# A change to a kernel

A Trainium2 kernel in raw Bass. Each change is traced through the code before it is run; then its result is given, and at the end why.

## The inputs

From the reference program:

~~~python
D_MODEL = 1024
BATCH = 1
SEQ = 1024
DEPTH = 2
DEC_BATCH = 8
DEC_SEQ = 8
PAST_LEN = 1024
PAGE_SIZE = 128
HEAD_DIM = 64
N_HEADS_A = 8
N_HEADS_B = 4
DIL_PAIRS = ((128, 1), (512, 4), (2048, 16))
WIN_MAX = 2048
Q_BLOCK = 128
ROPE_THETA = 500000.0
ROPE_DIM = HEAD_DIM // 4
A_W = N_HEADS_A * HEAD_DIM
B_W = N_HEADS_B * 2 * HEAD_DIM
D_IN = 3 * A_W + 3 * B_W
D_MIX = A_W + B_W
SPLITS = [A_W, 2 * A_W, 3 * A_W, 3 * A_W + B_W, 3 * A_W + 2 * B_W]
POOL_WINDOWS = (2, 4, 8, 16)
POOL_MAX = 16
POOL_STATE = POOL_MAX - 1
POOL_GROUP = D_MODEL // len(POOL_WINDOWS)
D_FF = -(-8 * D_MODEL // (3 * 256)) * 256
N_AB_LAYERS = (DEPTH + 1) // 2
N_POOL_LAYERS = DEPTH // 2
RMS_EPS = 1e-6
SUBLN_EPS = 1e-5
NEG = -1e30
kernel_name = 'hybrid_dilated_diff_pool_decoder_step'
_drawn_inputs = setup_inputs
def setup_inputs(seed: int = 0) -> dict:
    key = jax.random.key(seed)
    ks = jax.random.split(key, 24)
    f32 = jnp.float32
    n_pages = PAST_LEN // PAGE_SIZE
    n_phys = (5 * DEC_BATCH * n_pages + 3) // 4
    win = min(WIN_MAX, PAST_LEN)
    def nrm(k, shape, scale=1.0):
        return jax.random.normal(k, shape, f32) * scale
    perm = jax.random.permutation(ks[7], n_phys)[: DEC_BATCH * n_pages]
    page_table = perm.reshape(DEC_BATCH, n_pages).astype(jnp.int32)
    return {
        'x_prompt': nrm(ks[0], (BATCH, SEQ, D_MODEL)),
        'x_sample': nrm(ks[1], (DEC_BATCH, DEC_SEQ, D_MODEL)),
        'cache_k_b': nrm(ks[2], (N_AB_LAYERS, n_phys, PAGE_SIZE, N_HEADS_B, 2 * HEAD_DIM)),
        'cache_v_b': nrm(ks[3], (N_AB_LAYERS, n_phys, PAGE_SIZE, N_HEADS_B, 2 * HEAD_DIM)),
        'cache_win_k_a': nrm(ks[4], (N_AB_LAYERS, DEC_BATCH, win, N_HEADS_A, HEAD_DIM)),
        'cache_win_v_a': nrm(ks[5], (N_AB_LAYERS, DEC_BATCH, win, N_HEADS_A, HEAD_DIM)),
        'state_pool': nrm(ks[6], (N_POOL_LAYERS, DEC_BATCH, POOL_STATE, D_MODEL)),
        'page_table': page_table,
        'ln_mix': 1.0 + nrm(ks[8], (DEPTH, D_MODEL), 0.05),
        'ln_ffn': 1.0 + nrm(ks[9], (DEPTH, D_MODEL), 0.05),
        'ln_final': 1.0 + nrm(ks[10], (D_MODEL,), 0.05),
        'w_in': nrm(ks[11], (N_AB_LAYERS, D_MODEL, D_IN), D_MODEL ** -0.5),
        'w_out': nrm(ks[12], (N_AB_LAYERS, D_MIX, D_MODEL), D_MIX ** -0.5),
        'lambda_q1': nrm(ks[13], (N_AB_LAYERS, HEAD_DIM), 0.1),
        'lambda_k1': nrm(ks[14], (N_AB_LAYERS, HEAD_DIM), 0.1),
        'lambda_q2': nrm(ks[15], (N_AB_LAYERS, HEAD_DIM), 0.1),
        'lambda_k2': nrm(ks[16], (N_AB_LAYERS, HEAD_DIM), 0.1),
        'subln_g': 1.0 + nrm(ks[17], (N_AB_LAYERS, 2 * HEAD_DIM), 0.05),
        'pool_w': nrm(ks[18], (N_POOL_LAYERS, len(POOL_WINDOWS), POOL_GROUP, POOL_GROUP), POOL_GROUP ** -0.5),
        'pool_scale': 0.5 + nrm(ks[19], (N_POOL_LAYERS, D_MODEL), 0.05),
        'w_gate': nrm(ks[20], (DEPTH, D_MODEL, D_FF), D_MODEL ** -0.5),
        'w_up': nrm(ks[21], (DEPTH, D_MODEL, D_FF), D_MODEL ** -0.5),
        'w_down': nrm(ks[22], (DEPTH, D_FF, D_MODEL), D_FF ** -0.5),
    }
def setup_inputs(seed=0):
    import zlib
    import numpy as np
    out = dict(_drawn_inputs(seed))
    spreads = {}
    factors = {}
    for name, (base, spread) in spreads.items():
        noise = np.random.default_rng([zlib.crc32(name.encode()), seed]).standard_normal(out[name].shape)
        drawn = base * np.exp(spread * noise) if base else spread * noise
        out[name] = jnp.asarray(drawn.astype(out[name].dtype))
    for name, factor in factors.items():
        out[name] = (out[name] * factor).astype(out[name].dtype)
    return out
~~~

## The kernel

This version passes the check below. Parts that the changes do not touch are left out, as marked.

~~~python
from contextlib import ExitStack
import numpy as np
import concourse.bass as bass
from concourse import mybir
F32 = mybir.dt.float32
F32R = mybir.dt.float32r
I32 = mybir.dt.int32
ALU = mybir.AluOpType
ACT = mybir.ActivationFunctionType
AX = mybir.AxisListType
P = 128
D = 1024
KD = D // P
S = 1024
DB, T = 8, 8
NS = DB * T
# ... lines 17 to 20 left out
CH = ((0, 384), (384, 384), (768, 320))
NC = len(CH)
CW = 384
PAST = 1024
# ... lines 25 to 70 left out
    main, head, before, state, rows = [], [], [], [], []
# ... lines 72 to 81 left out
def build_step(nc, d):
    st = ExitStack()
    with st:
# ... lines 85 to 91 left out
        ident = persistent("ident", [P, P])
        ones = persistent("ones", [P, P])
        gains = persistent("gains", [P, 49])
        small = persistent("small", [P, 24])
# ... lines 96 to 120 left out
        toks = placed("toks", rest + 88064, [NS, 6, 512])
# ... lines 122 to 131 left out
        qblk = placed("qblk", q + 34816, [P, 2, DB, 4, 32])
        qcur = placed("qcur", q + 43008, [P, 2, 4, 32])
        knT = placed("knT", q + 44032, [P, 2, 4, NS])
        dmask = placed("dmask", q + 46080, [P, 2, PAST + NS])
        dnew = placed("dnew", q + 54784, [P, 2, 120])
        comb = placed("comb", q + 55744, [P, 3, 32])
# ... lines 138 to 166 left out
        ps = st.enter_context(nc.psum_tensor("ps", [P, 8, 512], F32))
        qs_dram = nc.dram_tensor("q_rows", [2, S, 512], F32, kind="Internal").ap()
        def sem(name):
            return st.enter_context(nc.semaphore(name))
        consts = d["consts"]
        def const(name, rows=P):
            o, n = OFF[name]
            return consts[0:rows, o:o + n]
# ... lines 175 to 206 left out
        proj_done = sem("proj_done")
        proj_rows = sem("proj_rows")
        rotary_products = sem("rotary_products")
        rows_rotated = sem("rows_rotated")
# ... lines 211 to 222 left out
        dec_tables_loaded = sem("dec_tables_loaded")
# ... lines 224 to 227 left out
        dec_q_zeroed = sem("dec_q_zeroed")
        dec_qk_turned = sem("dec_qk_turned")
        dec_qk_ready = sem("dec_qk_ready")
        dec_k_turned = sem("dec_k_turned")
        dec_k_odd = sem("dec_k_odd")
        dec_k_even = sem("dec_k_even")
        dec_q_current = sem("dec_q_current")
# ... lines 235 to 238 left out
        dec_recip = sem("dec_recip")
        dec_weights = sem("dec_weights")
        dec_p_turned = sem("dec_p_turned")
        dec_p_ready = sem("dec_p_ready")
        dec_values_done = sem("dec_values_done")
        dec_rows_out = sem("dec_rows_out")
# ... lines 245 to 250 stand in the diff
        v_loaded = [sem(f"v_loaded{i}") for i in range(2)]
        qk_ready = [sem("q_ready"), sem("k_ready")]
        scores_done = sem("scores_done")
        scores_masked = sem("scores_masked")
        exps_ready = sem("exps_ready")
        second_recip = sem("second_recip")
# ... lines 257 to 304 left out
        def unit_src(kind, layer, b):
            if kind == "out":
                return d["w_out"][0].rearrange("(k p) n -> p k n", p=P)[:, :, b * 256:(b + 1) * 256]
            if kind == "gate":
                return d["w_gate"][layer].rearrange("(k p) n -> p k n", p=P)[:, :, bass.ts(b, 256)]
            if kind == "up":
                return d["w_up"][layer].rearrange("(k p) n -> p k n", p=P)[:, :, bass.ts(b, 256)]
# ... lines 312 to 331 left out
        def gate_up_part(n, first):
            return (n % 2, n // 2) if first else divmod(n, NC)
# ... lines 334 to 407 left out
        def prompt_dve(dve):
            tt, ts, stt = dve.tensor_tensor, dve.tensor_scalar, dve.scalar_tensor_tensor
            def masked(u):
# ... lines 411 to 414 left out
                for s in range(2):
                    bank = score_bank(i, s)
                    dve.memset(small[:, 12 + 2 * (u % 2) + s:13 + 2 * (u % 2) + s], 0.0)
                    dve.tensor_tensor_reduce(sm[:, u % 4, s, 0:n], ps[:, bank:bank + 1 + i // 4].rearrange("p a n -> p (a n)")[:, 0:n],
                                             pmask[:, mix, S - n:S], 1.0, 3.0e38, ALU.add, ALU.min, pstat[:, u % 4, s, 0:1]).then_inc(scores_masked, 1)
            def weights(u):
                pair, mix, i, n = unit_at(u)
                for s in range(2):
                    st_ = pstat[:, u % 4, s]
                    dve.wait_ge(exps_ready, 2 * u + s + 1)
                    if mix and s:
                        dve.reciprocal(st_[:, 1:2], st_[:, 2:3]).then_inc(second_recip, 1)
                        dve.wait_ge(second_recip, u - 31)
                        ts(st_[:, 3:4], st_[:, 1:2], small[:, 6:7], None, ALU.mult).then_inc(weight_ready, 1)
                    else:
                        dve.reciprocal(st_[:, 3:4], st_[:, 2:3]).then_inc(weight_ready, 1)
            def combine(u):
                pair, mix, i, n = unit_at(u)
                if mix:
                    dve.wait_ge(weight_ready, 2 * u + 2)
                    dve.wait_ge(probs_ready, 64 + u - 31)
                    first = sm[:, u % 4, 0, 0:n]
                    stt(first, sm[:, u % 4, 1, 0:n], pstat[:, u % 4, 1, 3:4], first, ALU.mult, ALU.add).then_inc(probs_combined, 1)
# ... lines 438 to 479 left out
        def unit_high(act, n, slot, dst):
            act.wait_ge(unit_loaded[slot], raw_count(n, slot))
            act.activation(dst[:, 0], raw_of(n, slot), ACT.Copy).then_inc(unit_hi, 1)
        def unit_low(dve, n, slot, dst):
            dve.wait_ge(unit_hi, n + 1)
            dve.tensor_tensor(dst[:, 1], raw_of(n, slot), dst[:, 0].bitcast(F32), ALU.subtract).then_inc(unit_lo, 1)
# ... lines 486 to 488 left out
        def head_scale(dve, w):
            _, _, src, _ = head_chunk(w)
            dve.wait_ge(head_spread, w + 1)
            dve.scalar_tensor_tensor(src, src, small[:, 7:8], ps[:, spread_bank(w)], ALU.mult, ALU.mult).then_inc(head_scaled, 1)
# ... lines 493 to 504 left out
        def head_sums(pe, w):
            src, ready = squares_of(w)
            pe.wait_ge(head_squares_ready, ready)
            for t in range(4):
                q_ = pe.matmul(ps[:, 0, 4 * w + t:4 * w + t + 1], src[:, t * P:(t + 1) * P], ones[:, 0:1], start=True, stop=True)
            if w % 4 == 3:
                q_.then_inc(head_squares_summed, 1)
        def head_broadcast(pe, w):
# ... lines 513 to 517 left out
            for t in range(4):
                q_ = pe.matmul(ps[:, spread_bank(w), t * P:(t + 1) * P], ones[:], diag[:, 4 * (w % 2) + t], start=True, stop=True)
            q_.then_inc(head_spread, 1)
        def prompt_act(act):
# ... lines 522 to 541 left out
            def out(pair, g):
# ... lines 543 to 546 left out
                dst = ob[:, j, g * 512:(g + 1) * 512] if mix else xn[:, j, 0, g * 512:(g + 1) * 512]
                act.activation(dst, ps[:, 6 + g], ACT.Copy).then_inc(outputs_hi, 1)
# ... lines 549 to 570 left out
            act.activation(srms[:], ps[:, 3, 0:256], ACT.Sqrt, bias=small[:, 9:10], scale=1.0 / P).then_inc(sample_root, 1)
# ... lines 572 to 578 left out
        def prompt_pe(pe):
# ... lines 580 to 583 left out
            def turn_qk(pair, r):
# ... lines 585 to 589 left out
                for i in range(4):
                    q_ = pe.transpose(ps[:, 4 + t % 2, i * P:(i + 1) * P], qkv[:, pair % 2, part, 4 * half + i], ident[:])
                q_.then_inc(probs_turned, 1)
            def score_pieces(u):
                return [(c0, s) for c0 in range(0, unit_at(u)[3], 512) for s in range(2)]
            def scores(u, pieces):
# ... lines 596 to 604 left out
                for c0, s in pieces:
                    w = min(512, n - c0)
                    rows = head_rows(s)
                    q_ = mm(ps[:, score_bank(i, s) + c0 // 512, 0:w], qk[rows, pair % 2, 0, i * P:(i + 1) * P],
                            qk[rows, pair % 2, 1, c0:c0 + w], start=True, stop=True)
                if pieces[-1] == score_pieces(u)[-1]:
                    q_.then_inc(scores_done, 1)
            def turn_p(u, groups):
# ... lines 613 to 615 left out
                for s, k0, cnt in groups:
# ... lines 617 to 620 left out
                    for k in range(k0, k0 + cnt):
                        q_ = pe.transpose(ps[:, 4 + t % 2, (k - k0) * P:(k - k0 + 1) * P], sm[:, u % 4, s, k * P:(k + 1) * P], ident[:])
                    q_.then_inc(probs_turned, 1)
            def values(u):
# ... lines 625 to 635 left out
                for kt in range(i + 1):
                    for s in range(1 if mix else 2):
                        rows = slice(0, P) if mix else head_rows(s)
                        q_ = mm(ps[rows, 6 + g, (i % 4) * P:(i % 4 + 1) * P], qkv[:, pair % 2, 2, kt, rows], pT[:, u % 2, s, kt],
                                start=(kt == 0), stop=(kt == i))
                q_.then_inc(values_done, 1)
            for r in range(4):
                turn_qk(0, r)
            for step in range(UNITS + VALUE_LAG):
# ... lines 645 to 650 left out
                if 0 <= step - TURN_LAG < UNITS:
                    u = step - TURN_LAG
                    groups = turn_groups(u)
                    first = 1 if unit_at(u)[1] else 2
                    turn_p(u, groups[:first])
                    scores(step, pieces[2:])
                    if groups[first:]:
                        turn_p(u, groups[first:])
# ... lines 659 to 663 left out
                    pe.wait_ge(sample_squares_ready, 1)
                    pe.matmul(ps[:, 3, 0:256], ones[:], ssq[:], start=True, stop=True).then_inc(sample_squares_summed, 1)
                    head_sums(pe, 3)
                if step >= UNITS + 2:
                    head_broadcast(pe, step - UNITS - 2)
                if 0 <= step - VALUE_LAG < UNITS:
                    values(step - VALUE_LAG)
# ... lines 671 to 677 stand in the diff
        def _(sp):
            w_in = d["w_in"][0].rearrange("(k p) n -> p k n", p=P)
            def input_load(i):
                n = input_rows(i)
                if i >= 4:
                    sp.wait_ge(input_transposed, i - 3)
# ... lines 684 to 692 left out
            sp.dma_start(ident[:], const("ident")).then_inc(ident_loaded, 16)
# ... lines 694 to 699 left out
            sp.dma_start(cs[:], const("cs").rearrange("p (i c) -> p i c", i=9)).then_inc(rotary_loaded, 16)
# ... lines 701 to 711 left out
            def load_pages(pages, raw, name, s):
                for j, page in enumerate(pages):
                    sp.dma_start(raw[1][:, j], d[name][0, bass.ds(page, 1)].rearrange("a p h n -> p (a h n)")).then_inc(s[1], 16)
            def page_numbers(b):
                return [sp.value_load(ptab[0:1, bass.ds(b * NPAGE + j, 1)], min_val=0, max_val=NPHYS - 1) for j in range(NPAGE)]
            sp.dma_start(ptab[:], d["page_table"].rearrange("b n -> (b n)").rearrange("(a n) -> a n", a=1)).then_inc(page_table_loaded, 16)
            sp.wait_ge(proj_done, 45)
            load_window(0, kraw, "cache_win_k_a", dec_k_loaded)
# ... lines 720 to 730 stand in the diff
            sp.reg_mov(turned, 8)
            sp.reg_mov(used, 0)
            sp.wait_ge(dec_k_turned, 8)
            load_window(1, kraw, "cache_win_k_a", dec_k_loaded)
            with sp.Fori(0, DB - 2) as b:
                pages = page_numbers(b + 1)
# ... lines 737 to 760 left out
            for pair in range(8):
# ... lines 762 to 770 left out
                if pair == 0:
                    for m, name in enumerate(("maskA", "maskB")):
                        sp.dma_start(pmask[:, m], const(name)).then_inc(mask_loaded, 16)
# ... lines 774 to 810 left out
            for i in range(9):
                n = P if i < 8 else NS
                sp.wait_ge(out_rows_ready, i + 1)
                dst = d["o_y_p"][0, i * P:(i + 1) * P] if i < 8 else d["o_y_s"].rearrange("b t n -> (b t) n")
                sp.dma_start(dst, yrow[0:n, i % 3]).then_inc(out_stored[i % 3], 16)
# ... lines 816 to 818 left out
        def _(pool):
            for g in range(6):
                rot = ROPE0.get(g)
                for i in range(8):
                    t = g * 8 + i
                    if rot is None:
                        pool.wait_ge(proj_rows, g * 9 + i + 1)
                    else:
                        pool.wait_ge(rows_rotated, rot + i + 1)
                    dst = (qs_dram[g // 3, i * P:(i + 1) * P] if g % 3 == 0 else
# ... lines 829 to 834 stand in the diff
                    pool.wait_ge(rows_rotated, rot + 9)
                if g in (4, 5):
                    dst = d["o_kb_s" if g == 4 else "o_vb_s"][0].rearrange("b t h n -> (b t) (h n)")
                    pool.dma_start(dst, toks[:, g]).then_inc(sample_rows_stored, 16)
                if g in (1, 2):
                    dst = d["o_wk_s" if g == 1 else "o_wv_s"][0].rearrange("b t h n -> b t (h n)")
                    for b in range(DB):
                        pool.dma_start(dst[b, PAST - T:PAST], toks[b * T:(b + 1) * T, g]).then_inc(sample_rows_stored, 16)
            pool.wait_ge(sample_rows_stored, 16 * (2 + 2 * DB))
            def move_window(b):
                for src, dst in (("cache_win_k_a", "o_wk_s"), ("cache_win_v_a", "o_wv_s")):
                    a, o = (d[n][0, bass.ds(b, 1)].rearrange("a t h n -> (a t) (h n)") for n in (src, dst))
                    pool.dma_start(o[0:PAST - T], a[T:PAST]).then_inc(windows_moved, 16)
            for u in range(UNITS):
# ... lines 849 to 852 left out
                for s in range(1 if mix else 2):
                    pool.wait_ge(weight_ready, 2 * u + s + 1)
                    buf = sm[:, u % 4, s, 0:n]
                    pool.tensor_tensor(buf, buf, pstat[:, u % 4, s, 3:4].to_broadcast([P, n]), ALU.mult).then_inc(probs_ready, 1)
            for w in range(8):
# ... lines 858 to 860 left out
                for t in range(4):
                    r = pool.tensor_tensor(diag[:, 4 * (w % 2) + t], ident[:],
                                           obstat[:, 1, 4 * w + t:4 * w + t + 1].to_broadcast([P, P]), ALU.mult)
                r.then_inc(head_diags, 1)
            pool.wait_ge(windows_moved, 32 * DB)
            pool.dma_start(d["o_pl_s"][0][:, 0:STATE - T], d["state_pool"][0][:, T:STATE]).then_inc(state_stored, 16)
            pool.wait_ge(bands_loaded, 32)
            for i in range(9):
                rows = Y(i).rearrange("p (k n) -> p k n", n=P)
                n = P if i < 8 else NS
                pool.wait_ge(rows_scaled, i + 1)
                pool.tensor_tensor(rows, rows, pool_gain()[0:n], ALU.mult).then_inc(rows_ready, 1)
            pool.wait_ge(rows_ready, 9)
            pool.dma_start(d["o_pl_p"][0, 0], Y(7)[P - STATE:P]).then_inc(state_stored, 16)
            for b in range(DB):
                pool.dma_start(d["o_pl_s"][0, b, STATE - T:STATE], Y(8)[b * T:(b + 1) * T]).then_inc(state_stored, 16)
            pool.wait_ge(state_stored, 160)
        @block.scalar
        def _(act):
            def input_square(i):
# ... lines 881 to 886 left out
                act.activation(xstat[0:n, i, 1:2], xstat[0:n, i, 0:1], ACT.Sqrt, bias=small[0:n, 8:9], scale=1.0 / D).then_inc(input_rooted, 1)
# ... lines 888 to 895 left out
            def proj_hi(m):
                g, half = divmod(m, 2)
                act.wait_ge(proj_w_loaded[m % 2], 16 * (m // 2 + 1))
                if g >= 2:
                    act.wait_ge(proj_done, 9 * (g - 1))
                act.activation(wp[:, g % 2, 0, 4 * half:4 * half + 4], wpraw[:, m % 2], ACT.Copy).then_inc(proj_w_hi, 1)
            def proj_out(m):
                g, i = divmod(m, 9)
                act.wait_ge(proj_done, m + 1)
                if i < 8:
# ... lines 906 to 908 left out
                    act.activation(tok[:, t % 3], ps[:, proj_bank(m)], ACT.Copy).then_inc(proj_rows, 1)
                else:
                    act.activation(toks[:, g], ps[0:NS, proj_bank(m)], ACT.Copy).then_inc(proj_rows, 1)
# ... lines 912 to 925 left out
            act.activation(small[0:1, 2:4], small[0:1, 0:2], ACT.Exp).then_inc(lambda_exps, 1)
# ... lines 927 to 937 left out
            def dec_evac(tr):
                for j in range(0, 8, 2):
                    act.wait_ge(dec_k_turned, tr + j + 1)
                    act.activation(dkT[:, :, j * P:(j + 1) * P], TK(j), ACT.Copy).then_inc(dec_k_even, 1)
            def out_rows(dd):
                act.wait_ge(dec_values_done, dd + 1)
# ... lines 944 to 948 left out
            def dec_act(b, m, last=False):
                dd = b * 2 + m
                first = isinstance(dd, int) and dd == 0
                act.wait_ge(dec_negmax, dd + 1)
# ... lines 953 to 956 left out
                if not last:
                    act.wait_ge(dec_scores_done, dd + 1)
# ... lines 959 to 997 left out
            def hidden(layer, b, par):
                g0 = b * GU_PER + FFN_G[layer]
                first = isinstance(b, int) and b == 0
                act.wait_ge(group_done, FFN_A[layer] if first else b * ADD_PER + (FFN_A[layer] - ADD_PER))
# ... lines 1002 to 1120 left out
            for i in range(9):
                n = P if i < 8 else NS
# ... lines 1123 to 1125 left out
                act.activation(ystat[0:n, i, 1:2], ystat[0:n, i, 0:1], ACT.Sqrt, bias=small[0:n, 8:9],
                               scale=1.0 / D).then_inc(out_roots, 1)
        @block.vector
        def _(dve):
            tt, ts, stt = dve.tensor_tensor, dve.tensor_scalar, dve.scalar_tensor_tensor
            dve.memset(ones[:], 1.0).then_inc(fills_done, 1)
            dve.memset(small[:, 8:9], 1e-6).then_inc(fills_done, 1)
            dve.memset(small[:, 9:10], 1e-5).then_inc(fills_done, 1)
            def input_scale(i):
# ... lines 1135 to 1138 left out
                stt(xrow[0:n, i % 2], xin[0:n, i % 4], xstat[0:n, i, 2:3], first_gain[0:n], ALU.mult, ALU.mult).then_inc(input_scaled, 1)
# ... lines 1140 to 1149 left out
            def rotate(g, i):
                n = P if i < 8 else NS
                rows = tok[:, (g * 8 + i) % 3] if i < 8 else toks[:, g]
# ... lines 1153 to 1156 left out
                dve.wait_ge(proj_rows, g * 9 + i + 1)
                tt(co, r16, cs[0:n, i:i + 1, 0:16].to_broadcast([n, 8, 16]), ALU.mult).then_inc(rotary_products, 1)
                tt(si, r16, cs[0:n, i:i + 1, 16:32].to_broadcast([n, 8, 16]), ALU.mult).then_inc(rotary_products, 1)
                dve.wait_ge(rotary_products, 2 * c + 2)
                tt(r16[:, :, 0:8], co[:, :, 0:8], si[:, :, 8:16], ALU.subtract)
                tt(r16[:, :, 8:16], co[:, :, 8:16], si[:, :, 0:8], ALU.add).then_inc(rows_rotated, 1)
# ... lines 1163 to 1175 left out
            for j in range(2):
                dve.tensor_tensor_reduce(lamtmp[:, j], lamrow[:, 2 * j], lamrow[:, 2 * j + 1], 1.0, 0.0, ALU.mult, ALU.add,
                                         small[0:1, j:j + 1]).then_inc(lambda_dots, 1)
# ... lines 1179 to 1183 left out
            tt(small[0:1, 10:11], small[0:1, 2:3], small[0:1, 3:4], ALU.subtract).then_inc(small_ready, 1)
            dve.wait_ge(small_ready, 1)
            ts(small[0:1, 4:5], small[0:1, 10:11], LAM0, None, ALU.add).then_inc(small_ready, 1)
# ... lines 1187 to 1189 left out
            dve.tensor_copy(small[:, 5:6], ps[:, 2, 0:1]).then_inc(small_ready, 1)
            ts(small[:, 6:7], ps[:, 2, 0:1], -1.0, None, ALU.mult).then_inc(small_ready, 1)
            dve.wait_ge(gains_ready, 1)
            ts(small[:, 7:8], gains[:, 48:49], 1.0 - LAM0, None, ALU.mult).then_inc(small_ready, 1)
            dve.wait_ge(small_ready, 5)
            rotate(0, 8)
            proj_lo(4)
            proj_lo(5)
            for g in range(1, 6):
                for i in range(9 if g in ROPE0 else 0):
                    rotate(g, i)
# ... lines 1201 to 1223 stand in the diff
                    dve.tensor_copy(dkT[:, :, j * P:(j + 1) * P], TK(j)).then_inc(dec_k_odd, 1)
# ... lines 1225 to 1231 stand in the diff
                dve.wait_ge(dec_masked, dd + 1)
                ts(dstat[:, m, 1:2], dstat[:, m, 0:1], -0.125, None, ALU.mult).then_inc(dec_negmax, 1)
                if not final:
                    next_q(b + 1, m)
                if not (final and m):
                    dec_evac(dd * 8 + 8)
                dve.wait_ge(dec_exps, dd + 1)
                dve.reciprocal(dstat[:, m, 3:4], dstat[:, m, 2:3]).then_inc(dec_recip, 1)
                dve.wait_ge(dec_recip, dd + 1)
                mix_w = (dmix[:, 1, 0:32], comb[:, 2]) if m else (dmix[:, 0], comb[:, 0:2].rearrange("p a n -> p (a n)"))
                ts(*mix_w, dstat[:, m, 3:4], None, ALU.mult).then_inc(dec_weights, 1)
# ... lines 1243 to 1251 stand in the diff
            dec_dve(DB - 1, 0, True)
            dec_dve(DB - 1, 1, True)
            prompt_dve(dve)
            dve.wait_ge(attn_hi, 1)
            tt(xn[:, 0:4, 1, S:NT], osam[:, 0], xn[:, 0:4, 0, S:NT].bitcast(F32), ALU.subtract).then_inc(attn_lo, 1)
            for w in range(5):
# ... lines 1258 to 1261 left out
            def lo(n, slot, dst):
                unit_low(dve, n, slot, dst)
            def chunk_fold(r, c, k):
# ... lines 1265 to 1270 left out
                tt(sums[:, c0:c0 + cn], sums[:, c0:c0 + cn], sq_[:, fold % 2, 0:cn], ALU.add).then_inc(squares_added, 1)
# ... lines 1272 to 1276 left out
            def chunk_piece(r, f):
# ... lines 1278 to 1284 left out
                stt(pieces[:, f % 4, 0:cn], x[:, k, c0:c0 + cn], gains[:, GAIN[r] + k:GAIN[r] + k + 1], sums[:, c0:c0 + cn],
                    ALU.mult, ALU.mult).then_inc(norm_pieces, 1)
# ... lines 1287 to 1305 left out
            stt(samples, samples, small[:, 7:8], srms[:], ALU.mult, ALU.mult).then_inc(sample_scaled, 1)
# ... lines 1307 to 1309 left out
            def add(a, idx, k, c, scale=None):
                c0, cn = CH[c]
                dst = x[:, k, c0:c0 + cn]
                dve.wait_ge(group_done, a + 1)
                if scale is None:
                    tt(dst, ps[:, 4 + idx % 4, 0:cn], dst, ALU.add).then_inc(group_added, 1)
                else:
                    stt(dst, ps[:, 4 + idx % 4, 0:cn], scale, dst, ALU.mult, ALU.add).then_inc(group_added, 1)
            def hidden(layer, b, par):
                g0 = b * GU_PER + FFN_G[layer]
                first = isinstance(b, int) and b == 0
                for n in range(GU_PER + 1):
                    if n < GU_PER:
                        dve.wait_ge(silu_ready, g0 + (n + 1))
                        if not (first and layer == 0 and n < 2):
                            dve.wait_ge(hidden_lo, g0 + (n - 1))
                        cn = CH[gate_up_part(n, first)[1]][1]
                        tt(act_h[:, n % 2, 0:cn], act_s[:, n % 2, 0:cn], ps[:, 2 * (n % 2) + 1, 0:cn], ALU.mult).then_inc(hidden_ready, 1)
                    if n >= 1:
                        j, c = gate_up_part(n - 1, first)
# ... lines 1330 to 1333 left out
                    if n == 3 and not first:
                        ffn_lo(layer, b - 1, "down", 1 - par)
                    if n == 1 and first and layer == 1:
                        chunk_rest(3, 2)
            def adds(layer, b, splits=()):
                for idx in range(ADD_PER):
                    add(b * ADD_PER + (FFN_A[layer] + idx), idx, *divmod(idx, NC))
# ... lines 1341 to 1449 left out
            def out_row(i):
                n = P if i < 8 else NS
# ... lines 1452 to 1456 left out
                stt(yrow[0:n, i % 3], R2(i % 2, n), ystat[0:n, i, 2:3], final_gain[0:n], ALU.mult, ALU.mult).then_inc(out_rows_ready, 1)
            dve.wait_ge(final_gain_loaded, 16)
            for idx in range(ADD_PER):
                c, k = divmod(idx, KD)
                add(LAST_A + idx, idx, k, c)
# ... lines 1462 to 1466 left out
        def _(pe):
            mm = pe.matmul
            def product(out, pairs, last=None):
                n = len(pairs)
                for i, (w, m) in enumerate(pairs):
                    for q_, (a, b_) in enumerate(((1, 0), (0, 1), (0, 0))):
                        r = mm(out, w(a), m(b_), start=(i == 0 and q_ == 0), stop=(i == n - 1 and q_ == 2))
                return r
            def turn_input(i):
# ... lines 1476 to 1479 left out
                for k in range(KD):
                    r = pe.transpose(T2(0, n)[:, k], xin[0:n, i % 4, k * P:(k + 1) * P], ident[0:n, 0:n])
                r.then_inc(input_transposed, 1)
            def turn_scaled(i):
# ... lines 1484 to 1487 left out
                for k in range(KD):
                    r = pe.transpose(T2(1, n)[:, k], xrow[0:n, i % 2, k * P:(k + 1) * P], ident[0:n, 0:n])
                r.then_inc(scaled_turned, 1)
            def first_projection(i):
                n = input_rows(i)
                pe.wait_ge(scaled_lo, i + 1)
                if i >= 4:
                    pe.wait_ge(proj_rows, i - 3)
                for k in range(KD):
                    if i == 0 and k % 4 == 0:
                        pe.wait_ge(proj_w_lo, k // 4 + 1)
                    for q_, (a, b_) in enumerate(((1, 0), (0, 1), (0, 0))):
                        r = mm(ps[0:n, proj_bank(i)], xn[:, k, a, i * P:i * P + n], wp[:, 0, b_, k], start=(k == 0 and q_ == 0),
                               stop=(k == KD - 1 and q_ == 2))
                r.then_inc(proj_done, 1)
# ... lines 1503 to 1510 left out
            pe.transpose(ps[:, 3, 0:49], grow[:], ident[0:49, 0:49]).then_inc(gains_transposed, 1)
# ... lines 1512 to 1514 left out
            mm(ps[:, 2, 0:1], ones[0:1, :], small[0:1, 4:5], start=True, stop=True).then_inc(lambda_broadcast, 1)
# ... lines 1516 to 1520 left out
            for g in range(1, 6):
                pe.wait_ge(proj_w_lo, 2 * g + 2)
                for i in range(9):
                    n = P if i < 8 else NS
                    m = g * 9 + i
                    pe.wait_ge(proj_rows, max(m - 7, 9) if m >= 12 else m - 7)
                    if m in (10, 11):
# ... lines 1528 to 1534 stand in the diff
                    for jp in range(4):
                        q_ = pe.transpose(ps[:, 2 * m + a, 64 * jp:64 * jp + 64], toks[:, 3 * m + a, jp * P:(jp + 1) * P], ident[0:NS, 0:NS])
                    q_.then_inc(dec_qk_turned, 1)
            def dec_transposes(b, m):
                dd = b * 2 + m
# ... lines 1540 to 1547 stand in the diff
            def dec_scores(b, m):
                dd = b * 2 + m
                pe.wait_ge(dec_q_current, dd + 1)
                pe.wait_ge(dec_k_even, dd * 4 + 4)
                pe.wait_ge(dec_k_odd, dd * 4 + 4)
                if not (isinstance(dd, int) and dd == 0):
                    pe.wait_ge(dec_masked, dd)
                for a in range(3):
                    for jp in range(4):
# ... lines 1557 to 1567 stand in the diff
            def dec_values(b, m):
                dd = b * 2 + m
                pe.wait_ge(dec_p_ready, dd + 1)
                pe.wait_ge(dec_rows_out, dd)
                pe.wait_ge(dec_v_loaded[m], (b + 1) * (128 if m else 16))
                for j in range(9):
                    for jp in range(4):
                        rows, cols = slice(32 * jp, 32 * jp + 32), slice(jp * P, (jp + 1) * P)
                        w, v = ((dpT[:, m, j, rows], vraw[m][:, j, cols]) if j < 8 else
                                (dpT[0:NS, m, 8, rows], toks[:, 3 * m + 2, cols]))
                        q_ = mm(ps[rows, 3, 0:P], w, v, start=(j == 0), stop=(j == 8))
                q_.then_inc(dec_values_done, 1)
            def dec_combine(dd, m):
                pe.wait_ge(dec_rows_out, dd + 1)
                pe.wait_ge(dec_weights, dd + 1)
                if m:
                    mm(ps[:, 3, 256:288], dom[:], dmix[:, 1, 0:32], start=True, stop=True).then_inc(dec_combined, 1)
                else:
                    for hf in range(2):
                        h64 = slice(64 * hf, 64 * hf + 64)
                        q_ = mm(ps[h64, 3, 256:288], dom[:, h64], dmix[:, 0, 32 * hf:32 * hf + 32], start=True, stop=True)
                    q_.then_inc(dec_combined, 1)
            def dec_step(b, m, last=False):
                dd = b * 2 + m
                nxt = (b + 1, 0) if m else (b, 1)
                if not last:
# ... lines 1594 to 1603 stand in the diff
            dec_step(0, 1)
            with pe.Fori(1, DB - 1) as b:
                dec_step(b, 0)
                dec_step(b, 1)
            dec_step(DB - 1, 0)
            dec_step(DB - 1, 1, True)
            dec_combine(2 * DB - 1, 1)
# ... lines 1611 to 1618 left out
            def first_out_group():
# ... lines 1620 to 1622 left out
                for k in range(KD):
                    if k >= HEADS:
                        pe.wait_ge(attn_lo, k - HEADS + 2)
                    for q_, (a, b_) in enumerate(((1, 0), (0, 1), (0, 0))):
                        r = mm(ps[:, 4, 0:cn], ws[0][:, a, k * 256:k * 256 + P], xn[:, k, b_, c0:c0 + cn], start=(k == 0 and q_ == 0),
                               stop=(k == KD - 1 and q_ == 2))
# ... lines 1629 to 1652 left out
            def hidden(layer, b):
                g0 = b * GU_PER + FFN_G[layer]
                first = isinstance(b, int) and b == 0
                pe.wait_ge(unit_lo, unit_of(layer, "gate" if first else "up", b) + 1)
                for n in range(GU_PER):
                    j, c = gate_up_part(n, first)
                    if first and j == 0:
                        f0 = HL0[1 + 2 * layer] + 8 * (c + 1)
                        pe.wait_ge(norm_lo, f0)
                    if not (first and layer == 0 and n < 2):
                        pe.wait_ge(hidden_ready, g0 + (n - 1))
                    elif n == 0:
                        pe.wait_ge(roots_ready, 2)
                    if first and layer == 1 and n == 0:
                        pe.wait_ge(roots_ready, 5)
                    for a_ in range(2):
                        if first and n == 0 and a_:
                            chunk_sum(1 + 2 * layer, 2)
                        if first and n == 0 and a_:
                            pe.wait_ge(unit_lo, unit_of(layer, "up", 0) + 1)
                        q_ = product(ps[:, 2 * (n % 2) + a_, 0:CH[c][1]],
                                     [(lambda a, k=k: ws[a_][:, a, k * 256 + j * P:k * 256 + j * P + P], moving(k, c)) for k in range(KD)])
                    q_.then_inc(gate_up_done, 1)
            def turn_rows(i):
                n = P if i < 8 else NS
# ... lines 1678 to 1680 left out
                for k in range(KD):
                    q_ = pe.transpose(R2(i % 2, n)[:, k * P:(k + 1) * P], x[:, k, i * P:i * P + n], ident[:])
                q_.then_inc(rows_turned, 1)
            def turn_out(i):
                n = P if i < 8 else NS
# ... lines 1686 to 1688 left out
                for k in range(KD):
                    q_ = pe.transpose(R2(i % 2, n)[:, k * P:(k + 1) * P], x[:, k, i * P:i * P + n], ident[:])
                q_.then_inc(out_turned, 1)
            def down(layer, b, par):
                pe.wait_ge(hidden_lo, b * GU_PER + (FFN_G[layer] + GU_PER))
                pe.wait_ge(unit_lo, unit_of(layer, "down", b) + 1)
                last = isinstance(b, int)
# ... lines 1696 to 1714 left out
            def band(c, k):
# ... lines 1716 to 1725 left out
                for i in range(3 * c, 3 * c + 3):
                    o = ps[:, bank, (i % 3) * P:(i % 3 + 1) * P]
                    if i == 8:
                        pe.wait_ge(state_loaded, 16)
                        mm(o[:, 0:NS], stin[:, cols], bands[0:DB * STATE, 640 + g * NS:640 + (g + 1) * NS], start=True, stop=False)
                        q_ = mm(o[:, 0:NS], Y(8)[:, cols], bands[0:NS, 896 + g * NS:896 + (g + 1) * NS], start=False, stop=True)
                    elif i == 0:
                        mm(o[:, 0:16], Y(0)[:, cols], bands[:, 512 + g * 16:528 + g * 16], start=True, stop=True)
                        q_ = mm(o[:, 16:P], Y(0)[:, cols], bands[:, g * P + 16:(g + 1) * P], start=True, stop=True)
                    else:
                        mm(o, Y(i)[:, cols], bands[:, g * P:(g + 1) * P], start=True, stop=False)
                        q_ = mm(o[:, 0:16], Y(i - 1)[:, cols], bands[:, 576 + g * 16:592 + g * 16], start=False, stop=True)
                q_.then_inc(band_done, 1)
# ... lines 1739 to 1792 left out
~~~

## The check

Each version is built for the chip and then run in the instruction-level simulator with its race detector on. The run must end, and the outputs must be finite and agree with the reference within bounds. A version can fail by a data race, a semaphore race, a deadlock, NaN or inf, wrong values, a read of memory that it has not written, or a refusal by the build. The simulator fills memory that was never written with NaN and refuses most reads of bytes that still belong to an earlier tile.

## Change 1, to the kernel above

~~~diff
--- before.py
+++ after.py
@@ -245,6 +245,7 @@
         dec_combined = sem("dec_combined")
         dec_stored = sem("dec_stored")
         dec_mask_ready = sem("dec_mask_ready")
+        dec_mask_zeroed = sem("dec_mask_zeroed")
         dec_comb_ready = sem("dec_comb_ready")
         mask_loaded = sem("mask_loaded")
         qk_loaded = [sem(f"qk_loaded{i}") for i in range(2)]
@@ -671,7 +672,7 @@
             for w in range(2, 4):
                 head_broadcast(pe, w)
         def TK(j):
-            return ps[:, 4 + j % 2].rearrange("p (k n) -> p k n", n=P)
+            return ps[:, 4 + j % 3].rearrange("p (k n) -> p k n", n=P)
         KINDS = ("gate", "up", "down")
         TWOS = (PAIRS - 1) // 2
         @block.sync
@@ -720,11 +721,7 @@
             load_window(0, vraw, "cache_win_v_a", dec_v_loaded)
             sp.wait_ge(page_table_loaded, 16)
             pages = page_numbers(0)
-            sp.wait_ge(proj_rows, 54)
-            sp.wait_ge(rows_rotated, 36)
-            for name, dst in (("decA", dmask[:, 0, 0:PAST]), ("newA", dnew[:, 0]), ("newB", dnew[:, 1]), ("comb0", comb[:, 0]),
-                              ("comb1", comb[:, 1])):
-                sp.dma_start(dst, const(name)).then_inc(dec_tables_loaded, 16)
+            sp.wait_ge(proj_done, 54)
             load_pages(pages, kraw, "cache_k_b", dec_k_loaded)
             load_pages(pages, vraw, "cache_v_b", dec_v_loaded)
             turned, used = (sp.alloc_register(n) for n in ("turned", "used"))
@@ -829,6 +826,12 @@
                            d[{1: "o_wk_p", 2: "o_wv_p", 4: "o_kb_p", 5: "o_vb_p"}[g]][0, 0, i * P:(i + 1) * P]
                            .rearrange("t h n -> t (h n)"))
                     pool.dma_start(dst, tok[:, t % 3]).then_inc(rows_stored[t % 3], 16)
+                if g == 5:
+                    pool.wait_ge(proj_done, 54)
+                    for name, dst in (("decA", dmask[:, 0, 0:PAST]), ("newA", dnew[:, 0]), ("newB", dnew[:, 1]),
+                                      ("comb0", comb[:, 0]), ("comb1", comb[:, 1])):
+                        pool.dma_start(dst, const(name)).then_inc(dec_tables_loaded, 16)
+                    pool.memset(dmask[:, 1, 0:PAST], 0.0).then_inc(dec_mask_zeroed, 1)
                 if rot is None:
                     pool.wait_ge(proj_rows, g * 9 + 9)
                 else:
@@ -1201,23 +1204,21 @@
                 if g + 2 < 6:
                     proj_lo(2 * g + 4)
                     proj_lo(2 * g + 5)
-            dve.wait_ge(dec_tables_loaded, 80)
-            dve.memset(dmask[:, 1, 0:PAST], 0.0).then_inc(dec_mask_ready, 1)
-            dve.memset(qblk[:], 0.0).then_inc(dec_q_zeroed, 1)
-            stt(comb[:, 2], comb[:, 1], small[:, 6:7], comb[:, 0], ALU.mult, ALU.add).then_inc(dec_comb_ready, 1)
-            dve.wait_ge(dec_q_zeroed, 1)
-            dve.wait_ge(dec_qk_turned, 4)
-            for m in range(2):
-                for jp in range(4):
-                    for hf in range(2):
-                        h64 = slice(64 * hf, 64 * hf + 64)
-                        dve.tensor_copy(qblk[h64, m, :, jp, 8 * hf:8 * hf + 8],
-                                        ps[h64, 2 * m, 64 * jp:64 * jp + 64].rearrange("p (b t) -> p b t", t=T)).then_inc(dec_qk_ready, 1)
+            def query_blocks(m):
+                dve.wait_ge(dec_qk_turned, 2 * m + 2)
+                for hf in range(2):
+                    h64 = slice(64 * hf, 64 * hf + 64)
+                    dve.tensor_copy(qblk[h64, m, :, :, 8 * hf:8 * hf + 8],
+                                    ps[h64, 2 * m, 0:256].rearrange("p (j b t) -> p b j t", j=4, t=T)).then_inc(dec_qk_ready, 1)
                 dve.tensor_copy(knT[:, m], ps[:, 2 * m + 1, 0:256].rearrange("p (j n) -> p j n", n=NS)).then_inc(dec_qk_ready, 1)
-            dve.wait_ge(dec_qk_ready, 18)
+                dve.wait_ge(dec_qk_ready, 3 * m + 3)
+            def next_query(b, m):
+                dve.tensor_copy(qcur[:, m], qblk[:, m, bass.ds(b, 1)].rearrange("p a j n -> p (a j) n")).then_inc(dec_q_current, 1)
+            def next_mask(b, m):
+                dve.tensor_copy(dmask[:, m, PAST:PAST + NS], dnew[:, m, bass.ds(b * -8 + 56, NS)]).then_inc(dec_mask_ready, 1)
             def next_q(b, m):
-                dve.tensor_copy(qcur[:, m], qblk[:, m, bass.ds(b, 1)].rearrange("p a j n -> p (a j) n")).then_inc(dec_q_current, 1)
-                dve.tensor_copy(dmask[:, m, PAST:PAST + NS], dnew[:, m, bass.ds(b * -8 + 56, NS)]).then_inc(dec_mask_ready, 1)
+                next_query(b, m)
+                next_mask(b, m)
             def dec_evac(tr):
                 for j in range(1, 8, 2):
                     dve.wait_ge(dec_k_turned, tr + j + 1)
@@ -1225,7 +1226,7 @@
             def dec_dve(b, m, final):
                 dd = b * 2 + m
                 dve.wait_ge(dec_scores_done, dd + 1)
-                dve.wait_ge(dec_mask_ready, dd + 2)
+                dve.wait_ge(dec_mask_ready, dd + 1)
                 dve.memset(small[:, 11:12], 0.0)
                 dve.tensor_tensor_reduce(dse[:, m], ps[:, 0:3].rearrange("p a n -> p (a n)")[:, 0:PAST + NS], dmask[:, m], 1.0,
                                          -3.0e38, ALU.add, ALU.max, dstat[:, m, 0:1]).then_inc(dec_masked, 1)
@@ -1243,9 +1244,18 @@
                 dve.wait_ge(dec_p_turned, dd + 1)
                 dve.tensor_copy(dpT[:, m, 0:8], ps[:, 6:8].rearrange("p a (k n) -> p (a k) n", n=P))
                 dve.tensor_copy(dpT[0:64, m, 8], ps[0:64, 3, P:2 * P]).then_inc(dec_p_ready, 1)
-            next_q(0, 0)
+            dve.wait_ge(proj_done, 54)
+            dve.memset(qblk[:], 0.0).then_inc(dec_q_zeroed, 1)
+            dve.wait_ge(dec_q_zeroed, 1)
+            query_blocks(0)
+            next_query(0, 0)
+            dec_evac(0)
+            dve.wait_ge(dec_tables_loaded, 80)
+            dve.wait_ge(dec_mask_zeroed, 1)
+            next_mask(0, 0)
+            stt(comb[:, 2], comb[:, 1], small[:, 6:7], comb[:, 0], ALU.mult, ALU.add).then_inc(dec_comb_ready, 1)
+            query_blocks(1)
             next_q(0, 1)
-            dec_evac(0)
             with dve.Fori(0, DB - 1) as b:
                 dec_dve(b, 0, False)
                 dec_dve(b, 1, False)
@@ -1528,7 +1538,7 @@
                         pe.wait_ge(small_ready, 5)
                     product(ps[0:n, m % 8], [(lambda a, k=k: xn[:, k, a, i * P:i * P + n], lambda a, k=k: wp[:, g % 2, a, k])
                                              for k in range(KD)]).then_inc(proj_done, 1)
-            pe.wait_ge(proj_rows, 54)
+            pe.wait_ge(proj_rows, 52)
             pe.wait_ge(rows_rotated, 36)
             for m in range(2):
                 for a in range(2):
@@ -1540,8 +1550,10 @@
                 first = isinstance(b, int) and b == 0 and m == 0
                 pe.wait_ge(dec_k_loaded[m], (b + 1) * (128 if m else 16))
                 for j in range(8):
-                    if not (first and j < 2):
-                        pe.wait_ge(dec_k_odd if j % 2 else dec_k_even, dd * 4 + j // 2)
+                    if j >= 3:
+                        pe.wait_ge(dec_k_even if j % 2 else dec_k_odd, dd * 4 + (j - 1) // 2)
+                    elif j < 2 and not first:
+                        pe.wait_ge(dec_k_odd if j else dec_k_even, dd * 4)
                     for jp in range(4):
                         q_ = pe.transpose(TK(j)[:, jp], kraw[m][:, j, jp * P:(jp + 1) * P], ident[:])
                     q_.then_inc(dec_k_turned, 1)
@@ -1557,11 +1569,13 @@
                         mv = knT[:, m, jp] if a == 2 else dkT[:, jp, a * 512:(a + 1) * 512]
                         q_ = mm(ps[32 * jp:32 * jp + 32, a, 0:(64 if a == 2 else 512)], qcur[:, m, jp], mv, start=True, stop=True)
                 q_.then_inc(dec_scores_done, 1)
-            def dec_turn(dd, m):
+            def dec_turn(dd, m, last):
                 pe.wait_ge(dec_exps, dd + 1)
                 pe.wait_ge(dec_p_ready, dd)
-                for j in range(8):
-                    if j == 7:
+                for j in (4, 5, 6, 7, 0, 1, 2, 3):
+                    if j == 0 and not last:
+                        pe.wait_ge(dec_k_odd, dd * 4 + 7)
+                    if j == 3:
                         pe.wait_ge(dec_stored, dd)
                     pe.transpose(ps[:, 6 + j // 4, (j % 4) * P:(j % 4 + 1) * P], dse[:, m, j * P:(j + 1) * P], ident[:])
                 pe.transpose(ps[0:NS, 3, P:2 * P], dse[:, m, PAST:PAST + NS], ident[:]).then_inc(dec_p_turned, 1)
@@ -1594,10 +1608,11 @@
                     dec_transposes(*nxt)
                 if not (isinstance(dd, int) and dd == 0):
                     dec_combine(b * 2 + (m - 1), 1 - m)
-                dec_turn(dd, m)
+                dec_turn(dd, m, last)
                 if not last:
                     dec_scores(*nxt)
                 dec_values(b, m)
+            pe.wait_ge(proj_rows, 54)
             dec_transposes(0, 0)
             dec_scores(0, 0)
             dec_step(0, 0)
~~~

### Trace

1. Hunks in order.
- New semaphore `dec_mask_zeroed`.
- `TK(j)`: banks 4, 5 become banks 4, 5, 6.
- SP: `proj_rows`/`rows_rotated` waits and the five table loads leave; `proj_done` 54 gates the page loads.
- Pool at g == 5: `proj_done` 54, five table loads on `dec_tables_loaded`, memset of `dmask[:, 1, 0:PAST]`.
- DVE: `query_blocks(m)`, `next_query`, `next_mask` replace the block with `dec_qk_ready` 18.
- `dec_dve`: `dec_mask_ready` threshold dd + 2 becomes dd + 1.
- DVE prologue: blocks(0), query(0,0), evac(0), mask(0,0), comb, blocks(1), next_q(0,1).
- PE: `proj_rows` 52 before the token turns, new `dec_transposes` waits, `dec_turn` order and its wait on `dec_k_odd`, `proj_rows` 54 before `dec_transposes(0, 0)`.

2. Does three-bank rotation in `dec_transposes` free each bank? Banks for j = 0..7 are 4, 5, 6, 4, 5, 6, 4, 5. For j = 3 the earlier user is j = 0, evacuated by ACT as even count 1; the wait is `dec_k_even` ≥ 4dd + 1. For j = 4: user j = 1, `dec_k_odd` ≥ 4dd + 1. For j = 5: even 2, which is j = 2. For j = 6: odd 2, j = 3. For j = 7: even 3, j = 4. At j = 0 and 1 of a later dd, all evens and odds of the former one are in. These match.

3. Bank 6 is shared with `dec_turn`. Can transposes(dd+1), j = 2, overwrite P values that DVE still copies into `dpT`? PE ran `dec_values` of dd − 1 before them, which waits `dec_p_ready` ≥ dd, the increment on the copies' tail in DVE. In the other direction, `dec_turn(dd)` waits `dec_k_odd` ≥ 4dd + 7 before touching bank 6. The odd evacuations of dd+1 run 4dd + 5 to 4dd + 8, and the third is j = 5, the last user of bank 6. With dd = 0 this is 7, with dd = 14 it is 63. At the last step no further transposes exist, and `dec_scores` waited for the full counts. Bank 7 is outside TK. Closed.

4. Could the `dec_turn` wait hang? DVE runs `dec_evac(dd * 8 + 8)` before waiting for `dec_p_turned`, and transposes(dd+1) stand before `dec_turn(dd)` on PE. The evacuation needs nothing from the turn. ACT's middle lines are left out; its printed waits, `dec_negmax` and `dec_scores_done` dd + 1, are met earlier.

5. Is `proj_rows` 52 enough before the token turns? The last projections m = 48, 49, 50, 51 used banks 0, 1, 2, 3, and 52 counts m = 0..51. m = 52 and 53 sit in banks 4 and 5, and 54 is awaited before `dec_transposes(0, 0)`. The turned tokens are groups 0, 1, 3, 4, final at `rows_rotated` 36. Enough.

6. Pool tables: by g == 5 Pool has waited the g = 4 tail `rows_rotated` rot + 9. It then waits `proj_done` 54. Five loads give 80, the threshold DVE uses. The memset is 4-byte, in SBUF, legal on GpSimd, and DVE waits `dec_mask_zeroed` 1. The placements of `kraw`, `vraw` and the overlaid buffers are left out. One wp group is 32 KiB per partition, the size of a kraw plus a vraw slot, which agrees with release at `proj_done` 54. No fault is shown here.

7. Counts of the new query code: two copies plus `knT` give 3 per m, waits 3 and 6. The source `p (j b t) -> p b j t` has 4 × 8 × 8 = 256 columns and the destination is b, j, 8 columns. Column 64jp + 8b + t goes to block b, jp, as before. `dec_mask_ready`: (0,0) gives 1 and (0,1) gives 2; dd = 0 needs 1, dd = 1 needs 2. In the loop next_q(b+1, m) raises it by one per dd, so dd = 2 needs 3, raised during dd = 0. Consistent.

8. Which banks hold the turned tokens? PE writes `ps[:, 2 * m + a, ...]`: m = 0 gives banks 0, 1 and m = 1 gives banks 2, 3, columns 0..255. DVE reads bank 2 in `query_blocks(1)` from `ps[h64, 2 * m, 0:256]`. `dec_scores(0, 0)` writes `ps[32 * jp:32 * jp + 32, a, ...]` for a = 0, 1, 2, so with a = 2 it writes bank 2, columns 0:64, on all four quadrants. What holds that write until DVE has read bank 2?

9. The waits of `dec_scores(0, 0)` are `dec_q_current` ≥ 1, `dec_k_even` ≥ 4 and `dec_k_odd` ≥ 4; the `dec_masked` wait is skipped at dd = 0. In the old code `dec_q_current` 1 came from `next_q(0, 0)` after `dec_qk_ready` 18, thus after all reads of banks 0 to 3. In the new order `next_query(0, 0)` raises `dec_q_current` to 1 after `query_blocks(0)`, and `dec_evac(0)` raises `dec_k_odd` to 4. Both precede `query_blocks(1)`. ACT supplies the evens, and its printed evacuation waits only for `dec_k_turned`. PE itself never waits for `dec_qk_ready` between the token turns and the scores in the printed lines.

10. After `dec_evac(0)` DVE still waits for 80 on `dec_tables_loaded` and for the Pool memset, then does the mask copy, comb and the bank 2 reads. PE can by then be writing bank 2. Nothing orders the pair. The Trainium skill's PSUM page says a TensorE write and a VectorE access of one bank and quadrant at once is a collision and that engines need a semaphore guard by bank. If PE goes first, `qblk` m = 1 for jp = 0 also takes scores instead of queries. Bank 3 is not in this write; `dec_values(0, 0)` comes later, behind `dec_p_ready` 1, which DVE raises after its prologue.

11. Weighing: the bank rotation, counts and turn order hold on the printed lines. The unordered write of bank 2 by `dec_scores(0, 0)` against the reads in `query_blocks(1)` exists on every schedule, at the first decode step. The race detector should report it before any output comparison can matter; wrong values would be the secondary symptom. The forecast is a data race.

Verdict before the run: it fails with a data race (chance of passing: 4 in 100).

### Result

The version failed with a data race.

~~~text
PsumBankConflict: PSUM bank conflict (core 0): DVE READ(ps) and the earlier PE WRITE(ps) both use PSUM bank 2, partitions 0-31, and nothing orders them: the earlier instruction is PE instruction #1499 and engine DVE is only synchronized with PE instructions through #1490.
Prior Instruction I-8147 :  PE Matmult out=[dt.float32@ps_set+1024:[[4096, 32], [1, 64]]] in=[dt.float32@knT_90_set:[[512, 128], [1, 64]], dt.float32@qcur_89_set:[[256, 128], [1, 32]]] start_tensor_calc=True stop_tensor_calc=True tile_size=(128, 32) tile_position=(0, 0) 
Current Instruction I-3653 : DVE TensorCopy wait:S[dec_qk_turned]>=4 out=[dt.float32@qblk_88_set+1024:[[2048, 64], [32, 32], [1, 8]]] in=[dt.float32@ps_set+1024:[[4096, 64], [8, 8], [64, 4], [1, 8]]]  update:S[dec_qk_ready]++1
  Fi
~~~

## Trying a fix

Steps 8 to 10 found this: DVE's current `TensorCopy` in `query_blocks(1)`, waiting on `dec_qk_turned` 4, reads bank 2; PE's earlier matmul #1499 is `dec_scores(0, 0)` at a = 2, jp = 0, while DVE knows PE only through #1490.

~~~diff
--- before.py
+++ after.py
@@ -1250,4 +1250,5 @@
             query_blocks(0)
             next_query(0, 0)
+            query_blocks(1)
             dec_evac(0)
             dve.wait_ge(dec_tables_loaded, 80)
@@ -1255,5 +1256,4 @@
             next_mask(0, 0)
             stt(comb[:, 2], comb[:, 1], small[:, 6:7], comb[:, 0], ALU.mult, ALU.add).then_inc(dec_comb_ready, 1)
-            query_blocks(1)
             next_q(0, 1)
             with dve.Fori(0, DB - 1) as b:
~~~

`query_blocks(1)` ends on `dec_qk_ready` 6, and `dec_evac(0)` now follows it, so the `dec_k_odd` 4 that `dec_scores(0, 0)` awaits covers all reads of banks 0 to 3. `dec_qk_turned` 4 comes before the transposes on PE, so no cycle arises, and no count changes. Table loads stay off that path. The remaining risk is a fault hidden by the first one, likely in overlaid buffers whose placements are left out. Chance of passing: 80 in 100.

The patched version passed the check.

The run confirms the order that the move supplies; on a chip the version was not run. The patch cures the fault. The first odd evacuations now stand behind the `m` 1 copies. PE could instead wait for `dec_qk_ready` 6 before `dec_scores(0, 0)`, but with the copies left in place that would put the scores behind the table loads. The buffer risk in the forecast rested on left-out placements.

## Why change 1 failed

A PE write and a DVE read of one PSUM bank and quadrant must be ordered against each other; here the write must come after the reads, which still need the turned tokens. The rule is the message's; the Trainium skill's PSUM page says that such accesses at the same time raise a collision error with bad data, so a chip could be harmed too (not run). Before the change, `dve.wait_ge(dec_qk_ready, 18)` stood before the first `next_q(0, 0)`.

The trace in hindsight. The verdict before the run was right. Steps 8 to 10 decided it and hold. The recount agrees: old 2 × 9 = 18 copies, `dec_k_odd` 4dd + 7 for `j` 5, and `proj_rows` 52 covering `m` 0 to 51. Step 10 treats only `dec_values` for bank 3; `dec_turn` writes it earlier, likewise held back, by `dec_exps` 1. Steps 4 and 6 lean on left-out ACT lines and buffer placements. The patched version keeps the bank rotation, the Pool table loads and the reduced `proj_rows` wait, so the check found no fault in them.

To carry over. When a prologue is split so that a consumer's start signal comes before the second half of the reads, list every PSUM bank that the consumer writes next and check that each remaining read of it is ordered before that write.
